# A change to a kernel

A Trainium2 kernel in Tile. Each change is traced through the code before it is run; then its result is given, and at the end why.

## The inputs

From the reference program:

~~~python
D_MODEL = 1024
BATCH = 1
SEQ = 1024
DEPTH = 2
N_MIXERS = 2
GRID_W = 64
Q_BLOCK = 128
EPS = 1e-6
A_HEAD_DIM = 64
A_N_HEADS = D_MODEL // (2 * A_HEAD_DIM)
A_ROT = A_HEAD_DIM // 4
ROPE_THETA_1D = 500000.0
B_HEAD_DIM = 128
B_N_HEADS = D_MODEL // B_HEAD_DIM
B_N_KV = max(1, B_N_HEADS // 4)
B_GROUP = B_N_HEADS // B_N_KV
ROPE_THETA_AXIAL = 10000.0
D_FF = -(-8 * D_MODEL // (3 * 256)) * 256
N_A_LAYERS = (DEPTH + 1) // 2
N_B_LAYERS = DEPTH // 2
kernel_name = "hybrid_diffattn_axialgqa_adaln_encoder"
_drawn_inputs = setup_inputs
def setup_inputs(seed: int = 0) -> dict:
    key = jax.random.key(seed)
    ks = jax.random.split(key, 24)
    f32 = jnp.float32
    D = D_MODEL
    nrm = lambda k, shape, s: jax.random.normal(k, shape, f32) * s
    b_qkv_out = B_N_HEADS * B_HEAD_DIM + 2 * B_N_KV * B_HEAD_DIM
    return {
        "x": nrm(ks[0], (BATCH, SEQ, D), 1.0),
        "c": nrm(ks[1], (BATCH, D), 1.0),
        "ada_w": nrm(ks[2], (DEPTH, D, 6 * D), 0.5 * D ** -0.5),
        "ada_b": nrm(ks[3], (DEPTH, 6 * D), 0.01),
        "norm1_g": 1.0 + nrm(ks[4], (DEPTH, D), 0.02),
        "norm2_g": 1.0 + nrm(ks[5], (DEPTH, D), 0.02),
        "a_w_qkv": nrm(ks[6], (N_A_LAYERS, D, 3 * D), D ** -0.5),
        "a_w_o": nrm(ks[7], (N_A_LAYERS, D, D), D ** -0.5),
        "a_lam_q1": nrm(ks[8], (N_A_LAYERS, A_HEAD_DIM), 0.1),
        "a_lam_k1": nrm(ks[9], (N_A_LAYERS, A_HEAD_DIM), 0.1),
        "a_lam_q2": nrm(ks[10], (N_A_LAYERS, A_HEAD_DIM), 0.1),
        "a_lam_k2": nrm(ks[11], (N_A_LAYERS, A_HEAD_DIM), 0.1),
        "a_subln_g": 1.0 + nrm(ks[12], (N_A_LAYERS, 2 * A_HEAD_DIM), 0.02),
        "b_w_qkv": nrm(ks[13], (N_B_LAYERS, D, b_qkv_out), D ** -0.5),
        "b_w_o": nrm(ks[14], (N_B_LAYERS, B_N_HEADS * B_HEAD_DIM, D), (B_N_HEADS * B_HEAD_DIM) ** -0.5),
        "b_qnorm_g": 1.0 + nrm(ks[15], (N_B_LAYERS, B_HEAD_DIM), 0.02),
        "b_knorm_g": 1.0 + nrm(ks[16], (N_B_LAYERS, B_HEAD_DIM), 0.02),
        "f_w_in": nrm(ks[17], (DEPTH, D, 2 * D_FF), D ** -0.5),
        "f_w_out": nrm(ks[18], (DEPTH, D_FF, D), D_FF ** -0.5),
        "final_g": 1.0 + nrm(ks[19], (D,), 0.02),
    }
def setup_inputs(seed=0):
    import zlib
    import numpy as np
    out = dict(_drawn_inputs(seed))
    spreads = {}
    factors = {'ada_b': 3.309,
     'norm1_g': 8.0,
     'norm2_g': 6.912,
     'a_lam_q1': 6.535,
     'a_lam_k1': 8.0,
     'a_lam_q2': 64.0,
     'a_subln_g': 8.0,
     'b_qnorm_g': 8.0,
     'b_knorm_g': 8.0,
     'final_g': 8.307,
     'a_lam_k2': 8.0}
    for name, (base, spread) in spreads.items():
        noise = np.random.default_rng([zlib.crc32(name.encode()), seed]).standard_normal(out[name].shape)
        drawn = base * np.exp(spread * noise) if base else spread * noise
        out[name] = __import__('jax').numpy.asarray(drawn.astype(out[name].dtype))
    for name, factor in factors.items():
        out[name] = (out[name] * factor).astype(out[name].dtype)
    return out
~~~

## The kernel

This version passes the check below. Parts that the changes do not touch are left out, as marked.

~~~python
import numpy as np
import concourse.bass as bass
import concourse.tile as tile
from concourse import mybir
from concourse.masks import make_identity
F32 = mybir.dt.float32
F32R = mybir.dt.float32r
AF = mybir.ActivationFunctionType
ALU = mybir.AluOpType
AX = mybir.AxisListType
P = 128
S = 1024
D = 1024
KT = 8
NF = 22
CH = 512
EPS = 1e-6
WAHEAD = 150
SAHEAD = 60
L1_STEP = 2.6
FMAX = 3.40281e38
PSUM = bass.MemoryType.PSUM
C_ADAB = 0
C_N1 = 96
C_N2 = 112
C_FG = 128
C_C = 136
C_SUB = 144
C_QG = 145
C_KG = 146
C_LAM = 148
C_END = C_LAM
SH_A = [i ^ 8 if i < 16 else i for i in range(32)]
SH_B = [i ^ 16 for i in range(32)]
class Trunk:
    def __init__(self, tc, a, out):
        self.tc, self.nc, self.a, self.out = tc, tc.nc, a, out
        self.cnt = 0
        self.wlo = None
    def nm(self, s):
        self.cnt += 1
        return f"{s}_{self.cnt}"
    def t(self, pool, tag, shape=None, dt=F32):
        return pool.tile(list(shape or [P, S]), dt, tag=tag, name=self.nm(tag))
    def hslot(self, dt=F32R):
        return self.t(self.hp, "h", [P, CH], dt)
    def hpair(self):
        return (self.hslot(), self.hslot())
    def bank(self, tag):
        return self.t(self.banks[tag], tag, [P, CH])
    def weights(self, src, n=S, dst=None, raw=None):
        nc = self.nc
        if raw is None:
            raw = self.t(self.wp, "wraw")
        nc.sync.dma_start(out=raw[:, :n], in_=src)
        if dst is None:
            dst = self.t(self.wp, "whi", dt=F32R), self.t(self.wp, "wlo", dt=F32R)
        hi, lo = dst
        with self.tc.high_priority(offset=WAHEAD):
            self.split(hi[:, :n], lo[:, :n], raw[:, :n], self.wlo)
        return hi, lo
    def split(self, hi, lo, src, eng=None):
        self.nc.scalar.copy(out=hi, in_=src)
        (eng or self.nc.vector).tensor_tensor(out=lo, in0=src, in1=hi.bitcast(F32), op=ALU.subtract)
    def mm3(self, ps, w, xs, n, w0=0, first=True, last=True):
        whi, wlo = w
        mm = self.nc.tensor.matmul
        for k in range(n):
            ws = slice((w0 + k) * P, (w0 + k + 1) * P)
            xh, xl = xs[k]
            mm(ps, lhsT=whi[:, ws], rhs=xh, start=first and k == 0, stop=False)
            mm(ps, lhsT=whi[:, ws], rhs=xl, start=False, stop=False)
            mm(ps, lhsT=wlo[:, ws], rhs=xh, start=False, stop=last and k == n - 1)
    def ada_steps(self, layer, j, dst, pool, tag, apool):
        nc = self.nc
        box = {}
        def step(kt):
            w = self.t(pool, tag)
            nc.sync.dma_start(out=w, in_=self.a["ada_w"][layer, kt * P:(kt + 1) * P, j * D:(j + 1) * D])
            if kt == 0:
                box["acc"] = self.t(apool, "acc")
            if pool is self.wp:
                dst = box["acc"] if kt == 0 else w
                nc.scalar.activation(out=dst, in_=w, func=AF.Copy, scale=self.cond[:, kt:kt + 1])
                if kt:
                    nc.gpsimd.tensor_tensor(out=box["acc"], in0=box["acc"], in1=w, op=ALU.add)
            else:
                self.ada_acc(box["acc"], w, kt)
        def fin():
            ps = self.bank("M")
            self.rowsum(ps, box["acc"], 8)
            self.ada_out(ps, dst, layer, j, 0, 8)
        return [lambda kt=kt: step(kt) for kt in range(8)] + [fin]
    def ada_acc(self, acc, w, kt):
        sc = self.cond[:, kt:kt + 1]
        if kt == 0:
            self.nc.vector.tensor_scalar(out=acc, in0=w, scalar1=sc, scalar2=None, op0=ALU.mult)
        else:
            self.nc.vector.scalar_tensor_tensor(out=acc, in0=w, scalar=sc, in1=acc, op0=ALU.mult, op1=ALU.add)
    def ada_out(self, ps, dst, layer, j, d0, n):
        b = C_ADAB + layer * 48 + j * 8 + d0
        self.nc.vector.tensor_tensor(out=dst[:, d0:d0 + n], in0=ps[:, :n], in1=self.sm[:, b:b + n], op=ALU.add)
    def make_a(self, dst, g_col, scale):
        self.nc.vector.scalar_tensor_tensor(out=dst, in0=scale, scalar=1.0, in1=g_col, op0=ALU.add, op1=ALU.mult)
    def norm_acc(self, pool, x, d, box, eng=None, n=CH):
        nc = self.nc
        sq = self.t(pool, "sq" if d else "sqa", [P, CH])
        nc.scalar.activation(out=sq[:, :n], in_=x, func=AF.Square)
        if d == 0:
            box["sq"] = sq
        else:
            (eng or nc.gpsimd).tensor_tensor(out=box["sq"][:, :n], in0=box["sq"][:, :n], in1=sq[:, :n], op=ALU.add)
    def rowsum(self, ps, sq, n=4):
        for i in range(n):
            self.nc.tensor.matmul(ps[:, i:i + 1], lhsT=sq[:, i * P:(i + 1) * P], rhs=self.ones[:, 0:1], start=True, stop=True)
    def bcast(self, ps, r, n=4):
        nc = self.nc
        hi = self.t(self.sp, "rhi", [P, 4], F32R)
        lo = self.t(self.sp, "rlo", [P, 4], F32R)
        nc.vector.tensor_copy(out=hi[:, :n], in_=r)
        nc.vector.tensor_tensor(out=lo[:, :n], in0=r, in1=hi[:, :n].bitcast(F32), op=ALU.subtract)
        for i in range(n):
            o = ps[:, i * P:(i + 1) * P]
            nc.tensor.matmul(o, lhsT=hi[:, i:i + 1].to_broadcast([P, P]), rhs=self.identr, start=True, stop=False)
            nc.tensor.matmul(o, lhsT=lo[:, i:i + 1].to_broadcast([P, P]), rhs=self.identr, start=False, stop=True)
    def norm_rb(self, sq, n=4):
        nc = self.nc
        ps = self.bank("A")
        self.rowsum(ps, sq, n)
        v = self.t(self.sp, "v8", [P, 4])
        nc.vector.tensor_scalar(out=v[:, :n], in0=ps[:, :n], scalar1=1.0 / D, scalar2=EPS, op0=ALU.mult, op1=ALU.add)
        r = self.t(self.sp, "r8", [P, 4])
        nc.gpsimd.tensor_tensor(out=r[:, :n], in0=v[:, :n], in1=self.nhalf[:, :n], op=ALU.pow)
        self.bcast(ps, r[:, :n], n)
        return ps
    def norm_apply(self, pool, xs, rb, av, bv, hs):
        nc = self.nc
        def step(d):
            u = self.t(pool, "nt", [P, CH])
            b = bv[:, d:d + 1]
            nc.vector.scalar_tensor_tensor(out=u, in0=xs[d], scalar=av[:, d:d + 1], in1=rb, op0=ALU.mult, op1=ALU.mult)
            hi, lo = hs[d] = self.hpair()
            nc.scalar.activation(out=hi, in_=u, func=AF.Identity, bias=b, scale=1.0)
            nc.vector.scalar_tensor_tensor(out=lo, in0=u, scalar=b, in1=hi.bitcast(F32), op0=ALU.add, op1=ALU.subtract)
        return [lambda d=d: step(d) for d in range(KT)]
    def rope(self, pool, tag, z, cos, sin, mask, out, eng=None):
        nc = self.nc
        sh = self.t(pool, tag)
        nc.vector.stream_shuffle(sh, z, mask)
        eng = eng or nc.vector
        nc.gpsimd.tensor_tensor(out=z, in0=z, in1=cos, op=ALU.mult)
        eng.tensor_tensor(out=sh, in0=sh, in1=sin, op=ALU.mult)
        eng.tensor_tensor(out=out, in0=z, in1=sh, op=ALU.add)
    def split_halves(self, q):
        r = []
        for c in range(2):
            hl = self.hpair()
            self.split(hl[0], hl[1], q[:, c * CH:(c + 1) * CH])
            r.append(hl)
        return r
# ... lines 161 to 186 left out
    def v_natural(self, vp, vt):
        nc = self.nc
        hi = self.t(vp, "v", dt=F32R)
        lo = self.t(vp, "v", dt=F32R)
        for half in range(2):
            ps = self.bank("T")
            for i in range(4):
                k = half * 4 + i
                nc.tensor.transpose(ps[:, i * P:(i + 1) * P], vt[:, k * P:(k + 1) * P], self.ident)
            cs = slice(half * CH, half * CH + CH)
            self.split(hi[:, cs], lo[:, cs], ps)
        return hi, lo
    def p_tiles(self, pp):
        return [(self.t(pp, "pt", [P, 4, 256], F32R), self.t(pp, "pt", [P, 4, 256], F32R)) for _ in range(2)]
    def p_transpose(self, w, pt, qb):
        nc = self.nc
        for half in range(2):
# ... lines 204 to 209 left out
            self.split(hi[:, :, qb * P:(qb + 1) * P], lo[:, :, qb * P:(qb + 1) * P], src)
    def av(self, v, pt, ps):
        mm = self.nc.tensor.matmul
        vh, vl = v
        for k in range(KT):
            ks = slice(k * P, (k + 1) * P)
            hi, lo = pt[k // 4][0][:, k % 4, :], pt[k // 4][1][:, k % 4, :]
            mm(ps, lhsT=vh[:, ks], rhs=hi, start=(k == 0), stop=False)
            mm(ps, lhsT=vl[:, ks], rhs=hi, start=False, stop=False)
            mm(ps, lhsT=vh[:, ks], rhs=lo, start=False, stop=(k == KT - 1))
    def attention(self, units, fills, part1, part2, after, depth=2):
        st = [part1(*un) for un in units[:depth]]
        late = None
# ... lines 223 to 236 left out
    def run(self):
        tc, nc, a = self.tc, self.nc, self.a
        with tc.tile_pool(name="cp", bufs=1) as cp, tc.tile_pool(name="sp", bufs=2) as sp, \
                tc.tile_pool(name="wp", bufs=2) as wp, \
                tc.tile_pool(name="hp", bufs=50) as hp, \
                tc.tile_pool(name="pss", bufs=2, space=PSUM) as pss, \
                tc.tile_pool(name="pst", bufs=2, space=PSUM) as pst, \
                tc.tile_pool(name="psa", bufs=1, space=PSUM) as psa, \
                tc.tile_pool(name="psm", bufs=1, space=PSUM) as psm:
            self.cp, self.sp, self.wp, self.hp, self.pss = cp, sp, wp, hp, pss
            self.banks = {"T": pst, "A": psa, "M": psm}
            sm = self.sm = cp.tile([P, C_END], F32, name="sm")
            nc.sync.dma_start(out=sm, in_=a["small"])
            self.ident = cp.tile([P, P], F32, name="ident")
            make_identity(nc, self.ident)
            self.identr = cp.tile([P, P], F32R, name="identr")
            nc.vector.tensor_copy(out=self.identr, in_=self.ident)
            self.ones = cp.tile([P, 1], F32, name="ones")
            nc.vector.memset(self.ones, 1.0)
            self.nhalf = cp.tile([P, 8], F32, name="nhalf")
            nc.vector.memset(self.nhalf, -0.5)
            self.cond = cp.tile([P, 8], F32, name="cond")
            nc.scalar.activation(out=self.cond, in_=sm[:, C_C:C_C + 8], func=AF.Silu)
            self.mods = [[cp.tile([P, 8], F32, name=f"mod{i}_{j}") for j in range(6)] for i in range(2)]
            self.avec = [[cp.tile([P, 8], F32, name=f"a{i}_{j}") for j in range(2)] for i in range(2)]
            o_dram = [self.dram(f"o{i}") for i in range(2)]
            x_dram = self.dram("xs")
            hs, proj0 = self.start()
            ow = self.layer0_attn(hs, proj0, o_dram[0])
            hs = self.ffn(0, ow, x_dram)
            ow = self.layer1_attn(hs, o_dram[1], x_dram)
            self.ffn(1, ow, None)
    def dram(self, name):
        return self.tc.dram_tile([KT, P, S], F32, name=name)
    def start(self):
        nc, a = self.nc, self.a
        m, av = self.mods[0], self.avec[0][0]
        hs = [[None] * KT, [None] * KT]
        S0, S1 = self.t(self.pss, "S"), self.t(self.pss, "S")
        accs = [[S0[:, :CH], S0[:, CH:]], [S1[:, :CH], S1[:, CH:]], [self.bank("T"), None]]
        with self.tc.tile_pool(name="st", bufs=2) as st, self.tc.tile_pool(name="stx", bufs=4) as stx, \
                self.tc.tile_pool(name="stw", bufs=1) as stw, \
                self.tc.tile_pool(name="sta", bufs=4) as sta:
# ... lines 280 to 295 left out
            def norm(c, rows):
                for d in range(KT):
                    ps = self.bank("AT"[d % 2])
                    for i in range(4):
                        nc.tensor.transpose(ps[:, i * P:(i + 1) * P], rows[i][:, d * P:(d + 1) * P], self.ident)
                    xs[c][d] = self.hslot(F32)
                    nc.scalar.copy(out=xs[c][d], in_=ps)
            def load_ada(q):
                for j in (1, 0):
                    aq[q, j] = w = self.t(sta, "aq", [P, 8, 256])
                    c0 = j * D + q * 256
                    nc.sync.dma_start(out=w, in_=a["ada_w"][0, :, c0:c0 + 256].rearrange("(k p) n -> p k n", p=P))
# ... lines 308 to 351 left out
        self.w0 = ws[2]
        return hs, accs
    def lam(self, tp):
        nc, cp, sm = self.nc, self.cp, self.sm
        raw = self.t(tp, "tmp")
# ... lines 357 to 360 left out
        s = cp.tile([P, 2], F32, name="lams")
        nc.vector.tensor_reduce(out=s, in_=pr, op=ALU.add, axis=AX.X)
        e = cp.tile([P, 2], F32, name="lame")
        nc.scalar.activation(out=e, in_=s, func=AF.Exp)
        lam = cp.tile([P, 4], F32, name="lam")
# ... lines 366 to 375 left out
        self.subg = cp.tile([P, 1], F32, name="subg")
        nc.vector.tensor_scalar(out=self.subg, in0=sm[:, C_SUB:C_SUB + 1], scalar1=0.8, scalar2=None, op0=ALU.mult)
    def layer0_attn(self, hs, tiles, od):
        nc, tc, a = self.nc, self.tc, self.a
        m = self.mods[0]
        self.wlo = nc.gpsimd
        with tc.tile_pool(name="a_tab", bufs=1, reuse_waits="tile") as tab, \
                tc.tile_pool(name="a_v", bufs=2, reuse_waits="tile") as vp, \
                tc.tile_pool(name="a_tmp", bufs=3, reuse_waits="tile") as tp, \
                tc.tile_pool(name="a_e", bufs=5, reuse_waits="tile") as ep, \
                tc.tile_pool(name="a_p", bufs=6, reuse_waits="tile") as pp:
# ... lines 387 to 392 left out
            def rope_fin(h, i, z):
                self.rope(tp, "tmp", z, cos, sin, SH_A, z, nc.gpsimd if h else None)
                ready[h, i] = self.pack_k(z) if i else self.pack_q(z)
            def evac(i, z, c, ps):
                nc.scalar.activation(out=z[:, c * CH:(c + 1) * CH], in_=ps, func=AF.Copy, scale=0.125 if i == 0 else 1.0)
            def qkv_steps(h):
                box = {}
                def mm(i, c):
                    if c == 0:
                        box["w"] = self.weights(a["wqkvA"][h * 3 + i])
                        box["z"] = self.t(tab, "vz") if i == 2 else self.t(tp, "tmp")
                    ps = self.bank("M")
                    self.mm3(ps, box["w"], hs[c], KT)
                    evac(i, box["z"], c, ps)
                    if c == 1:
                        if i < 2:
                            rope_fin(h, i, box["z"])
                        else:
                            vt[h] = box["z"]
                return [lambda i=i, c=c: mm(i, c) for i in range(3) for c in range(2)]
# ... lines 413 to 416 left out
                        tiles[i][c] = self.bank("M")
# ... lines 418 to 423 left out
            vs = {0: self.v_natural(vp, vt[0])}
            ada = []
            for j in (2, 4, 3):
                ada += self.ada_steps(0, j, m[j], self.wp, "wraw", tab)
            fills = []
            wo = self.wo = OutProj(self, a["woA"], od, a["xT"], m[2])
            for h in range(8):
                f = qkv_steps(h + 1) if h < 7 else wo.part_a()
                e = ada[h * 4:(h + 1) * 4]
                for u in range(8):
# ... lines 434 to 437 left out
            def part1(h, u):
                if u % 4 == 0:
                    s4[h, u // 4] = self.t(self.sp, "s4", [P, 4])
                return self.diff_scores(ready[h, 0], ready[h, 1], u, ep, s4[h, u // 4])
            def part2(h, u, w):
                if u % 2 == 0:
                    pts[0] = self.p_tiles(pp)
                self.p_transpose(w, pts[0], u % 2)
# ... lines 446 to 482 left out
        with self.tc.high_priority(offset=SAHEAD):
# ... lines 484 to 488 left out
        nc, sp = self.nc, self.sp
        o = self.t(tp, "tmp")
        nc.scalar.copy(out=o[:, :CH], in_=ps)
# ... lines 492 to 509 left out
    def layer1_attn(self, hs, od, xsrc):
        nc, tc, a = self.nc, self.tc, self.a
        m = self.mods[1]
        with tc.tile_pool(name="b_tab", bufs=1, reuse_waits="tile") as tab, \
                tc.tile_pool(name="b_v", bufs=2, reuse_waits="tile") as vp, \
                tc.tile_pool(name="b_tmp", bufs=4, reuse_waits="tile") as tp, \
                tc.tile_pool(name="b_e", bufs=3, reuse_waits="tile") as ep, \
                tc.tile_pool(name="b_p", bufs=6, reuse_waits="tile") as pp:
# ... lines 518 to 520 left out
            ks, vs, qs, vt = {}, {}, {}, {}
            def steps(idx, kind, n, reload=False, bank=None):
                box = {}
                def mm(c):
# ... lines 525 to 541 left out
                    if c == 1:
                        fin()
                def fin():
                    if kind == "v":
                        vt[n] = box["z"]
                        return
                    ps = self.bank("M")
                    self.rowsum(ps, box["sq"], 8)
                    ss = self.t(self.sp, "qss", [P, 8])
                    nc.vector.tensor_scalar(out=ss, in0=ps[:, :8], scalar1=1.0 / 128, scalar2=EPS, op0=ALU.mult, op1=ALU.add)
                    r = self.t(self.sp, "qr", [P, 8])
                    nc.gpsimd.tensor_tensor(out=r, in0=ss, in1=self.nhalf, op=ALU.pow)
                    q = box["sq"]
                    self.rope(ep, "e", box["z"], cos, sin, SH_B, q)
                    if kind == "k":
                        for c in range(2):
                            rb = self.bank("M")
                            self.bcast(rb, r[:, c * 4:c * 4 + 4])
                            cs = slice(c * CH, c * CH + CH)
                            nc.vector.tensor_tensor(out=q[:, cs], in0=q[:, cs], in1=rb, op=ALU.mult)
                        ks[n] = self.split_halves(q)
                    else:
                        nc.vector.tensor_scalar(out=r, in0=r, scalar1=128.0 ** -0.5, scalar2=None, op0=ALU.mult)
                        qs[n] = (self.split_halves(q), r)
# ... lines 566 to 580 left out
            for i, f in enumerate(proj):
                fills[int(i * L1_STEP)].append(f)
            p0 = int(17 * L1_STEP) + 1
            for i, f in enumerate(wo.part_a()):
                fills[p0 + i * (64 - p0) // 16].append(f)
            units = [(h, u) for h in range(8) for u in range(8)]
            pts = {}
            def part1(h, u):
                return self.gqa_scores(qs[h], ks[h // 4], u, ep)
            def part2(h, u, w):
                if u % 2 == 0:
                    pts[0] = self.p_tiles(pp)
                self.p_transpose(w, pts[0], u % 2)
# ... lines 594 to 613 left out
        ps = self.t(self.pss, "S")
# ... lines 615 to 622 left out
        sm = self.t(self.sp, "sum1", [P, 1])
        with self.tc.high_priority(offset=SAHEAD):
# ... lines 625 to 630 left out
    def ffn(self, layer, wo, xdst):
        nc, tc, a = self.nc, self.tc, self.a
        m = self.mods[layer]
        gate2 = m[5]
        groups = [range(0, 6), range(6, 12), range(12, 17), range(17, 22)]
        with tc.tile_pool(name="n1", bufs=2, reuse_waits="tile") as npool, \
                tc.tile_pool(name="gp", bufs=24, reuse_waits="tile") as gp, \
                tc.tile_pool(name="gf", bufs=2, reuse_waits="tile") as gfp, \
                tc.tile_pool(name="gfa", bufs=1, reuse_waits="tile") as gfa, \
                tc.tile_pool(name="aw", bufs=2, reuse_waits="tile") as awp:
            self.make_a(self.avec[layer][1], self.sm[:, C_N2 + layer * 8:C_N2 + layer * 8 + 8], m[4])
            hs = [None, None]
            xs = wo.xs
            hs = [[None] * KT, [None] * KT]
            todo = []
            for c in range(2):
                sq = wo.part_b(npool, gp, c, todo)
                todo = self.norm_apply(npool, xs[c], self.norm_rb(sq), self.avec[layer][1], m[3], hs[c])
            for s in todo:
                s()
            ada = []
            if layer == 0:
                for i, j in ((0, 5), (1, 1), (1, 0), (1, 2), (1, 4), (1, 3), (1, 5)):
                    ada += self.ada_steps(i, j, self.mods[i][j], awp, "aw", gfa)
            na = 0
            for gi, fs in enumerate(groups):
                gs = [[], []]
                lead = 2 if gi == 0 else 0
                for c in range(2 if lead else 0):
                    for f in fs[:lead]:
                        self.ffn_in(layer, f, c, self.w_in(layer, f), hs, gs, gp, gfp)
                for f in fs[lead:]:
                    w = self.w_in(layer, f)
                    for c in range(2):
                        self.ffn_in(layer, f, c, w, hs, gs, gp, gfp)
                    want = min((f + 1) * len(ada) // 20, len(ada))
                    while na < want:
                        ada[na]()
                        na += 1
                last = gi == len(groups) - 1
                src = lambda d: self.weights(a["w_out"][layer, d, :, fs[0] * P:(fs[-1] + 1) * P], len(fs) * P)
                if not last:
                    for d in range(KT):
                        w = src(d)
                        for c in range(2):
                            self.ffn_out(w, gs[c], d, gate2, xs[c][d])
                    continue
                if layer == 0:
                    self.make_a(self.avec[1][0], self.sm[:, C_N1 + 8:C_N1 + 16], self.mods[1][1])
                hn = [[None] * KT, [None] * KT]
                todo = [lambda: None] * KT
                parts = [(0, 0, CH), (1, 0, CH)] if layer == 0 else [(0, 0, CH), (1, 0, CH // 2), (1, CH // 2, CH)]
                for c, n0, n1 in parts:
                    box = {}
                    n = n1 - n0
                    xc = [x[:, n0:n1] for x in xs[c]]
                    gc = [(hi[:, n0:n1], lo[:, n0:n1]) for hi, lo in gs[c]]
                    cs = slice(c * CH + n0, c * CH + n1)
                    for d in range(KT):
                        self.ffn_out(src(d), gc, d, gate2, xc[d], n)
                        if layer == 0:
                            nc.sync.dma_start(out=xdst[d, :, cs], in_=xc[d])
                        self.norm_acc(npool, xc[d], d, box, nc.vector if layer and d == KT - 1 else None, n)
                        if todo:
                            todo.pop(0)()
                    rb = self.norm_rb(box["sq"], n // P)
                    if layer == 0:
                        todo = self.norm_apply(npool, xs[c], rb, self.avec[1][0], self.mods[1][0], hn[c])
                    else:
                        todo = [lambda d=d, n=n, cs=cs, rb=rb, x=xc[d]: self.final(npool, x, rb, d, n, cs) for d in range(KT)]
                for s in todo:
                    s()
        return hn
    def final(self, pool, x, rb, d, n, cs):
        t = self.t(pool, "nt", [P, CH])
        self.nc.vector.scalar_tensor_tensor(out=t[:, :n], in0=x, scalar=self.sm[:, C_FG + d:C_FG + d + 1], in1=rb[:, :n], op0=ALU.mult, op1=ALU.mult)
        self.nc.sync.dma_start(out=self.out[d, :, cs], in_=t[:, :n])
    def w_in(self, layer, f):
        return [self.weights(self.a["w_in"][layer, 2 * f + i]) for i in range(2)]
    def ffn_in(self, layer, f, c, w, hs, gs, gp, gfp):
        nc = self.nc
        ps = self.t(self.pss, "S")
        for i in range(2):
            self.mm3(ps[:, i * CH:(i + 1) * CH], w[i], hs[c], KT)
        g = self.t(gfp, "gf", [P, CH])
        hi, lo = self.t(gp, "g", [P, CH], F32R), self.t(gp, "g", [P, CH], F32R)
        nc.scalar.activation(out=g, in_=ps[:, :CH], func=AF.Silu)
        nc.vector.tensor_tensor(out=g, in0=g, in1=ps[:, CH:], op=ALU.mult)
        self.split(hi, lo, g)
        gs[c].append((hi, lo))
    def ffn_out(self, w, gs, d, gate2, x, n=CH):
        ps = self.bank(("T", "T", "M")[d % 3])[:, :n]
        self.mm3(ps, w, gs, len(gs))
        self.nc.vector.scalar_tensor_tensor(out=x, in0=ps, scalar=gate2[:, d:d + 1], in1=x, op0=ALU.mult, op1=ALU.add)
class OutProj:
    def __init__(self, tr, w, od, xsrc, gate):
        self.tr, self.w, self.od, self.xsrc, self.gate = tr, w, od, xsrc, gate
        self.xs = [[None] * KT, [None] * KT]
        self.os = [[None] * 8, [None] * 8]
    def store(self, h, c, o):
        tr = self.tr
        if h < 7:
            tr.nc.sync.dma_start(out=self.od[h, :, c * CH:(c + 1) * CH], in_=o)
        else:
            self.os[c][h] = tr.hpair()
            tr.split(*self.os[c][h], o)
    def load(self, h):
        tr = self.tr
        f = tr.t(tr.wp, "wraw")
        tr.nc.sync.dma_start(out=f, in_=self.od[h])
        for c in range(2):
            self.os[c][h] = tr.hpair()
            tr.split(*self.os[c][h], f[:, c * CH:(c + 1) * CH])
    def acc(self, w, c, d, h0, n):
        tr = self.tr
        ps = tr.bank("M" if h0 == 0 else ("T", "T", "M")[d % 3])
        tr.mm3(ps, w, self.os[c][h0:h0 + n], n)
        x = self.xs[c][d]
        tr.nc.vector.scalar_tensor_tensor(out=x, in0=ps, scalar=self.gate[:, d:d + 1], in1=x, op0=ALU.mult, op1=ALU.add)
    def part_a(self):
        tr = self.tr
        def step(d, c):
            if c == 0:
                if d == 0:
                    for h in range(4):
                        self.load(h)
                if d in (2, 3):
                    self.load(d + 2)
                self.wa = tr.weights(self.w[d, :, :CH], CH)
            self.xs[c][d] = tr.hslot(F32)
            tr.nc.sync.dma_start(out=self.xs[c][d], in_=self.xsrc[d, :, c * CH:(c + 1) * CH])
            self.acc(self.wa, c, d, 0, 4)
        return [lambda d=d, c=c: step(d, c) for d in range(KT) for c in range(2)]
    def part_b(self, npool, gp, c, todo):
        tr = self.tr
        if c == 0:
            self.ws = []
            for d in range(KT):
                dst = tr.t(gp, "g", [P, CH], F32R), tr.t(gp, "g", [P, CH], F32R)
                self.ws.append(tr.weights(self.w[d, :, CH:], CH, dst))
        box = {}
        for d in range(KT):
            self.acc(self.ws[d], c, d, 4, 4)
            tr.norm_acc(npool, self.xs[c][d], d, box)
            if todo:
                todo.pop(0)()
        return box["sq"]
def _tiles(w):
    k, n = w.shape
    return w.reshape(k // P, P, n // P, P).transpose(2, 1, 0, 3).reshape(n // P, P, k)
def _rope_tables():
    f32 = np.float32
    def angles(pos, half, theta):
        freqs = (f32(theta) ** (-np.arange(half, dtype=f32) / f32(half))).astype(f32)
        ang = pos.astype(f32)[:, None] * freqs[None, :]
        return np.cos(ang).astype(f32).T, np.sin(ang).astype(f32).T
    t = np.arange(S)
    ta = np.zeros((2, P, S), f32)
    ta[0] = 1.0
    c, s = angles(t, 8, 500000.0)
    for b in (0, 64):
        ta[0, b:b + 8] = c
        ta[0, b + 8:b + 16] = c
        ta[1, b:b + 8] = -s
        ta[1, b + 8:b + 16] = s
    tb = np.zeros((2, P, S), f32)
    for half, pos in ((0, t // 64), (1, t % 64)):
        c, s = angles(pos, 32, 10000.0)
        for q in range(2):
            b = half * 64 + q * 32
            tb[0, b:b + 16] = c[q * 16:q * 16 + 16]
            tb[0, b + 16:b + 32] = c[q * 16:q * 16 + 16]
            tb[1, b:b + 16] = -s[q * 16:q * 16 + 16]
            tb[1, b + 16:b + 32] = s[q * 16:q * 16 + 16]
    return ta, tb
def _perm_b():
    p = []
    for half in range(2):
        for q in range(2):
            b = half * 64 + q * 16
            p += list(range(b, b + 16)) + list(range(b + 32, b + 48))
    return np.array(p)
def _pack(inputs):
    g = {k: np.asarray(v) for k, v in inputs.items()}
    f32 = np.float32
    arr = {}
# ... lines 817 to 829 left out
    arr["w_out"] = np.stack([_tiles(g["f_w_out"][i]) for i in range(2)])
    ta, tb = _rope_tables()
    arr["ropeA"], arr["ropeB"] = ta, tb
    sm = np.zeros((P, C_END), f32)
# ... lines 834 to 846 left out
def kernel(**inputs):
# ... lines 848 to 851 left out
    aps = {k: nc.dram_tensor(f"in_{k}", v.shape, mybir.dt.from_np(v.dtype), kind="ExternalInput").ap() for k, v in arrays.items()}
    out = nc.dram_tensor("out_t", (KT, P, S), F32, kind="ExternalOutput").ap()
# ... lines 854 to 859 left out
~~~

## The check

Each version is built for the chip and then run in the instruction-level simulator with its race detector on. The run must end, and the outputs must be finite and agree with the reference within bounds. A version can fail by a data race, a semaphore race, a deadlock, NaN or inf, wrong values, a read of memory that it has not written, or a refusal by the build. The simulator fills memory that was never written with NaN and refuses most reads of bytes that still belong to an earlier tile. Tile gives a tile its slot at its first write; tiles of one tag take their slots in the order in which the code first writes them, while other ready work may be reordered; a deadlock over slots is found when the kernel is built.

## Change 1, to the kernel above

~~~diff
--- before.py
+++ after.py
@@ -15,7 +15,11 @@
 NF = 22
 CH = 512
 EPS = 1e-6
-WAHEAD = 150
+WAHEAD = 60
+FT = 8
+LEAD = 2
+RP = 4
+RAW = 5
 SAHEAD = 60
 L1_STEP = 2.6
 FMAX = 3.40281e38
@@ -91,6 +95,23 @@
             self.rowsum(ps, box["acc"], 8)
             self.ada_out(ps, dst, layer, j, 0, 8)
         return [lambda kt=kt: step(kt) for kt in range(8)] + [fin]
+    def ada_half(self, layer, j, dst, pool, half):
+        nc = self.nc
+        box = {}
+        c0 = j * D + half * CH
+        def step(kt):
+            w = self.w_tile(self.a["ada_w"][layer, kt * P:(kt + 1) * P, c0:c0 + CH])
+            if kt == 0:
+                box["acc"] = self.t(pool, "acc", [P, CH])
+            acc = box["acc"]
+            nc.scalar.activation(out=w if kt else acc, in_=w, func=AF.Copy, scale=self.cond[:, kt:kt + 1])
+            if kt:
+                nc.gpsimd.tensor_tensor(out=acc, in0=acc, in1=w, op=ALU.add)
+        def fin():
+            ps = self.bank("M")
+            self.rowsum(ps, box["acc"], 4)
+            self.ada_out(ps, dst, layer, j, 4 * half, 4)
+        return [lambda kt=kt: step(kt) for kt in range(8)] + [fin]
     def ada_acc(self, acc, w, kt):
         sc = self.cond[:, kt:kt + 1]
         if kt == 0:
@@ -104,7 +125,7 @@
         self.nc.vector.scalar_tensor_tensor(out=dst, in0=scale, scalar=1.0, in1=g_col, op0=ALU.add, op1=ALU.mult)
     def norm_acc(self, pool, x, d, box, eng=None, n=CH):
         nc = self.nc
-        sq = self.t(pool, "sq" if d else "sqa", [P, CH])
+        sq = self.t(pool, "ft", [P, CH])
         nc.scalar.activation(out=sq[:, :n], in_=x, func=AF.Square)
         if d == 0:
             box["sq"] = sq
@@ -136,7 +157,7 @@
     def norm_apply(self, pool, xs, rb, av, bv, hs):
         nc = self.nc
         def step(d):
-            u = self.t(pool, "nt", [P, CH])
+            u = self.t(pool, "ft", [P, CH])
             b = bv[:, d:d + 1]
             nc.vector.scalar_tensor_tensor(out=u, in0=xs[d], scalar=av[:, d:d + 1], in1=rb, op0=ALU.mult, op1=ALU.mult)
             hi, lo = hs[d] = self.hpair()
@@ -237,13 +258,12 @@
     def run(self):
         tc, nc, a = self.tc, self.nc, self.a
         with tc.tile_pool(name="cp", bufs=1) as cp, tc.tile_pool(name="sp", bufs=2) as sp, \
-                tc.tile_pool(name="wp", bufs=2) as wp, \
                 tc.tile_pool(name="hp", bufs=50) as hp, \
                 tc.tile_pool(name="pss", bufs=2, space=PSUM) as pss, \
                 tc.tile_pool(name="pst", bufs=2, space=PSUM) as pst, \
                 tc.tile_pool(name="psa", bufs=1, space=PSUM) as psa, \
                 tc.tile_pool(name="psm", bufs=1, space=PSUM) as psm:
-            self.cp, self.sp, self.wp, self.hp, self.pss = cp, sp, wp, hp, pss
+            self.cp, self.sp, self.hp, self.pss = cp, sp, hp, pss
             self.banks = {"T": pst, "A": psa, "M": psm}
             sm = self.sm = cp.tile([P, C_END], F32, name="sm")
             nc.sync.dma_start(out=sm, in_=a["small"])
@@ -261,10 +281,12 @@
             self.avec = [[cp.tile([P, 8], F32, name=f"a{i}_{j}") for j in range(2)] for i in range(2)]
             o_dram = [self.dram(f"o{i}") for i in range(2)]
             x_dram = self.dram("xs")
-            hs, proj0 = self.start()
-            ow = self.layer0_attn(hs, proj0, o_dram[0])
+            with tc.tile_pool(name="wp0", bufs=2) as self.wp:
+                hs, proj0 = self.start()
+                ow = self.layer0_attn(hs, proj0, o_dram[0])
             hs = self.ffn(0, ow, x_dram)
-            ow = self.layer1_attn(hs, o_dram[1], x_dram)
+            with tc.tile_pool(name="wp1", bufs=2, reuse_waits="tile") as self.wp:
+                ow = self.layer1_attn(hs, o_dram[1], x_dram)
             self.ffn(1, ow, None)
     def dram(self, name):
         return self.tc.dram_tile([KT, P, S], F32, name=name)
@@ -423,13 +445,13 @@
                     vt[0] = z
             vs = {0: self.v_natural(vp, vt[0])}
             ada = []
-            for j in (2, 4, 3):
+            for j in (2, 4, 3, 5):
                 ada += self.ada_steps(0, j, m[j], self.wp, "wraw", tab)
             fills = []
             wo = self.wo = OutProj(self, a["woA"], od, a["xT"], m[2])
             for h in range(8):
                 f = qkv_steps(h + 1) if h < 7 else wo.part_a()
-                e = ada[h * 4:(h + 1) * 4]
+                e = ada[h * 36 // 7:(h + 1) * 36 // 7]
                 for u in range(8):
                     n, k = len(f), len(e)
                     fills.append(f[-(-u * n // 8):-(-(u + 1) * n // 8)] + e[u * k // 8:(u + 1) * k // 8])
@@ -580,6 +602,11 @@
             fills = [[] for _ in range(64)]
             for i, f in enumerate(proj):
                 fills[int(i * L1_STEP)].append(f)
+            ada = []
+            for j in (2, 4, 3, 5):
+                ada += self.ada_steps(1, j, m[j], self.wp, "wraw", tab)
+            for i, f in enumerate(ada):
+                fills[4 + i * 44 // 36].append(f)
             p0 = int(17 * L1_STEP) + 1
             for i, f in enumerate(wo.part_a()):
                 fills[p0 + i * (64 - p0) // 16].append(f)
@@ -628,99 +655,227 @@
             nc.vector.reciprocal(out=sm, in_=sm)
         nc.gpsimd.tensor_scalar(out=e, in0=e, scalar1=sm, scalar2=0.0, op0=ALU.mult, op1=ALU.add)
         return e
+    def norm_parts(self, ft, bslot, tmp, xs, rb, av, bv, c, h0, ops):
+        nc = self.nc
+        h1 = {}
+        def h_of(d, h):
+            u = self.t(ft, "ft", [P, CH])
+            nc.vector.scalar_tensor_tensor(out=u, in0=xs[d], scalar=av[:, d:d + 1], in1=rb, op0=ALU.mult, op1=ALU.mult)
+            nc.scalar.activation(out=h, in_=u, func=AF.Identity, bias=bv[:, d:d + 1], scale=1.0)
+            return h
+        def put(i, f, eng=None):
+            hi, lo = bslot(), bslot()
+            self.split(hi, lo, f, eng)
+            ops[i].append((hi, lo))
+        def comb(i, a, b, op, eng=None, eng2=None):
+            t = self.t(ft, "ft", [P, CH])
+            (eng or nc.vector).tensor_tensor(out=t, in0=a, in1=b, op=op)
+            return lambda: put(i, t, eng2)
+        def step0(d):
+            h0[d] = h_of(d, bslot(F32))
+            if d < 4:
+                put(2, h0[d])
+            else:
+                comb(4, h0[d], h0[d - 4], ALU.subtract)()
+        def step1(d):
+            e, f = h_of(d, self.t(ft, "ft", [P, CH])), h_of(d + 4, tmp())
+            comb(3, e, f, ALU.subtract)()
+            put(5, f)
+            comb(6, h0[d], e, ALU.add, nc.gpsimd, nc.gpsimd)()
+            h1[d] = f
+        def step2(d):
+            f = h1[d]
+            p1 = comb(1, h0[d], f, ALU.add, nc.gpsimd)
+            p7 = comb(7, h0[d + 4], f, ALU.add)
+            p1()
+            p7()
+        if c == 0:
+            return [lambda d=d: step0(d) for d in (0, 4, 1, 5, 2, 6, 3, 7)]
+        return [lambda d=d: step1(d) for d in range(4)] + [lambda d=d: step2(d) for d in range(4)]
+    def w_tile(self, src):
+        raw = self.t(self.rw, "raw", [P, CH])
+        self.nc.sync.dma_start(out=raw, in_=src)
+        return raw
+    def w_pair(self):
+        return self.t(self.rp, "whi", [P, CH], F32R), self.t(self.rp, "wlo", [P, CH], F32R)
+    def w_split(self, src):
+        hi, lo = self.w_pair()
+        raw = self.w_tile(src)
+        with self.tc.high_priority(offset=WAHEAD):
+            self.split(hi, lo, raw)
+        return hi, lo
+    def w_operands(self, layer, f):
+        raw = {}
+        def blk(i, j):
+            if (i, j) not in raw:
+                raw[i, j] = self.w_tile(self.a["w_in"][layer, 2 * f + i - 1, :, (j - 1) * CH:j * CH])
+            return raw[i, j]
+        comb = {1: (1, 1, 2, 2, ALU.add, False), 2: (2, 1, 2, 2, ALU.add, True), 5: (1, 1, 1, 2, ALU.add, False),
+                6: (2, 1, 1, 1, ALU.subtract, False), 7: (1, 2, 2, 2, ALU.subtract, True)}
+        def get(i):
+            hi, lo = self.w_pair()
+            if i in comb:
+                a, b, c, d, op, last = comb[i]
+                x, y = blk(a, b), blk(c, d)
+                t = x if last else y if i == 6 else self.t(self.rw, "raw", [P, CH])
+                with self.tc.high_priority(offset=WAHEAD):
+                    self.nc.gpsimd.tensor_tensor(out=t, in0=x, in1=y, op=op)
+                    self.split(hi, lo, t)
+            else:
+                x = blk(*{3: (1, 1), 4: (2, 2), 8: (1, 2), 9: (2, 1)}[i])
+                with self.tc.high_priority(offset=WAHEAD):
+                    self.split(hi, lo, x)
+            return hi, lo
+        return get
     def ffn(self, layer, wo, xdst):
         nc, tc, a = self.nc, self.tc, self.a
         m = self.mods[layer]
         gate2 = m[5]
-        groups = [range(0, 6), range(6, 12), range(12, 17), range(17, 22)]
-        with tc.tile_pool(name="n1", bufs=2, reuse_waits="tile") as npool, \
-                tc.tile_pool(name="gp", bufs=24, reuse_waits="tile") as gp, \
-                tc.tile_pool(name="gf", bufs=2, reuse_waits="tile") as gfp, \
-                tc.tile_pool(name="gfa", bufs=1, reuse_waits="tile") as gfa, \
-                tc.tile_pool(name="aw", bufs=2, reuse_waits="tile") as awp:
+        with tc.tile_pool(name="hb", bufs=22, reuse_waits="tile") as hb, \
+                tc.tile_pool(name="gp", bufs=8, reuse_waits="tile") as gp, \
+                tc.tile_pool(name="aa", bufs=1, reuse_waits="tile") as aa, \
+                tc.tile_pool(name="rw", bufs=RAW, reuse_waits="tile") as rw, \
+                tc.tile_pool(name="rp", bufs=RP, reuse_waits="tile") as rp, \
+                tc.tile_pool(name="ft", bufs=FT, reuse_waits="tile") as ft:
+            self.rp, self.rw = rp, rw
             self.make_a(self.avec[layer][1], self.sm[:, C_N2 + layer * 8:C_N2 + layer * 8 + 8], m[4])
-            hs = [None, None]
             xs = wo.xs
-            hs = [[None] * KT, [None] * KT]
+            cnt = [0, 0]
+            def wslot():
+                cnt[0] += 1
+                return self.t(gp, "g", [P, CH], F32R) if cnt[0] <= 8 else self.t(hb, "hb", [P, CH], F32R)
+            def bslot(dt=F32R):
+                cnt[1] += 1
+                n = cnt[1]
+                return self.hslot(dt) if n <= 18 or 24 < n <= 40 else self.t(hb, "hb", [P, CH], dt)
+            ops = {i: [] for i in range(1, 8)}
+            h0 = {}
             todo = []
             for c in range(2):
-                sq = wo.part_b(npool, gp, c, todo)
-                todo = self.norm_apply(npool, xs[c], self.norm_rb(sq), self.avec[layer][1], m[3], hs[c])
+                sq = wo.part_b(ft, wslot, c, todo)
+                todo = self.norm_parts(ft, bslot, lambda: self.t(gp, "g", [P, CH]), xs[c], self.norm_rb(sq), self.avec[layer][1], m[3], c, h0, ops)
             for s in todo:
                 s()
             ada = []
             if layer == 0:
-                for i, j in ((0, 5), (1, 1), (1, 0), (1, 2), (1, 4), (1, 3), (1, 5)):
-                    ada += self.ada_steps(i, j, self.mods[i][j], awp, "aw", gfa)
-            na = 0
-            for gi, fs in enumerate(groups):
-                gs = [[], []]
-                lead = 2 if gi == 0 else 0
-                for c in range(2 if lead else 0):
-                    for f in fs[:lead]:
-                        self.ffn_in(layer, f, c, self.w_in(layer, f), hs, gs, gp, gfp)
-                for f in fs[lead:]:
-                    w = self.w_in(layer, f)
-                    for c in range(2):
-                        self.ffn_in(layer, f, c, w, hs, gs, gp, gfp)
-                    want = min((f + 1) * len(ada) // 20, len(ada))
-                    while na < want:
-                        ada[na]()
-                        na += 1
-                last = gi == len(groups) - 1
-                src = lambda d: self.weights(a["w_out"][layer, d, :, fs[0] * P:(fs[-1] + 1) * P], len(fs) * P)
-                if not last:
-                    for d in range(KT):
-                        w = src(d)
-                        for c in range(2):
-                            self.ffn_out(w, gs[c], d, gate2, xs[c][d])
-                    continue
+                for i, j in ((1, 1), (1, 0)):
+                    for half in range(2):
+                        ada += self.ada_half(i, j, self.mods[i][j], aa, half)
+            gs = [[], []]
+            unit = {}
+            tt = nc.vector.tensor_tensor
+            f_tile = lambda: self.t(ft, "ft", [P, CH])
+            flip = [0]
+            def prod(i, get):
+                n = flip[0] % 7
+                flip[0] += 1
+                if n < 4:
+                    if n % 2 == 0:
+                        unit["S"] = self.t(self.pss, "S")
+                    ps = unit["S"][:, n % 2 * CH:(n % 2 + 1) * CH]
+                else:
+                    ps = self.bank("TTA"[n - 4])
+                self.mm3(ps, get(i), ops[i], 4)
+                return ps
+            def add(t, ps):
+                tt(out=t, in0=t, in1=ps, op=ALU.add)
+            def plain(f, c):
+                get = self.w_operands(layer, f)
+                ps = self.t(self.pss, "S")
+                for h, (i, j) in enumerate((((5, 2), (8, 4)), ((2, 2), (4, 4))) if c == 0 else (((5, 5), (3, 3)), ((2, 5), (9, 3)))):
+                    o = ps[:, h * CH:(h + 1) * CH]
+                    self.mm3(o, get(i[0]), ops[i[1]], 4, last=False)
+                    self.mm3(o, get(j[0]), ops[j[1]], 4, first=False)
+                g = f_tile()
+                nc.scalar.activation(out=g, in_=ps[:, :CH], func=AF.Silu)
+                glu(c, g, ps[:, CH:])
+            def glu(c, x, y):
+                hi, lo = self.t(gp, "g", [P, CH], F32R), self.t(gp, "g", [P, CH], F32R)
+                tt(out=x, in0=x, in1=y, op=ALU.mult)
+                self.split(hi, lo, x)
+                gs[c].append((hi, lo))
+            def fast(f, mid):
+                get = self.w_operands(layer, f)
+                gate1, up1, gate0, up0 = (f_tile() for _ in range(4))
+                nc.scalar.copy(out=gate1, in_=prod(3, get))
+                p = prod(1, get)
+                nc.scalar.copy(out=gate0, in_=p)
+                tt(out=up1, in0=gate1, in1=p, op=ALU.add)
+                mid()
+                p = prod(5, get)
+                tt(out=gate0, in0=gate0, in1=p, op=ALU.subtract)
+                add(gate1, p)
+                nc.scalar.activation(out=gate1, in_=gate1, func=AF.Silu)
+                add(up1, prod(6, get))
+                if ada:
+                    ada.pop(0)()
+                add(gate0, prod(7, get))
+                p = prod(2, get)
+                tt(out=up1, in0=up1, in1=p, op=ALU.subtract)
+                nc.scalar.copy(out=up0, in_=p)
+                p = prod(4, get)
+                add(gate0, p)
+                add(up0, p)
+                if ada:
+                    ada.pop(0)()
+                nc.scalar.activation(out=gate0, in_=gate0, func=AF.Silu)
+                glu(1, gate1, up1)
+                glu(0, gate0, up0)
+            def w_out(p, h):
+                return self.w_split(a["w_out"][layer, p, h])
+            def out(p):
+                cur = [gs[0][:], gs[1][:]]
+                gs[0].clear(), gs[1].clear()
+                def go():
+                    for h in range(4):
+                        w = w_out(p, h)
+                        for d in (2 * h, 2 * h + 1):
+                            for c in range(2):
+                                self.ffn_out(w, cur[c], d, gate2, xs[c][d])
+                return go
+            for c in range(2):
+                for f in range(LEAD):
+                    plain(f, c)
+            pend = out(0)
+            for f in range(LEAD, NF - 1):
+                fast(f, pend or (lambda: None))
+                pend = out(f // 2) if f % 2 else None
+            for c in range(2):
+                plain(NF - 1, c)
+            if layer == 0:
+                self.make_a(self.avec[1][0], self.sm[:, C_N1 + 8:C_N1 + 16], self.mods[1][1])
+            hn = [[None] * KT, [None] * KT]
+            todo = [lambda: None] * KT
+            ws = [w_out(NF // 2 - 1, h) for h in range(4)]
+            parts = [(0, 0, CH), (1, 0, CH)] if layer == 0 else [(0, 0, CH), (1, 0, CH // 2), (1, CH // 2, CH)]
+            for c, n0, n1 in parts:
+                box = {}
+                n = n1 - n0
+                xc = [x[:, n0:n1] for x in xs[c]]
+                gc = [(hi[:, n0:n1], lo[:, n0:n1]) for hi, lo in gs[c]]
+                cs = slice(c * CH + n0, c * CH + n1)
+                for d in range(KT):
+                    self.ffn_out(ws[d // 2], gc, d, gate2, xc[d], n)
+                    if layer == 0:
+                        nc.sync.dma_start(out=xdst[d, :, cs], in_=xc[d])
+                    self.norm_acc(ft, xc[d], d, box, nc.vector if layer and d == KT - 1 else None, n)
+                    if todo:
+                        todo.pop(0)()
+                rb = self.norm_rb(box["sq"], n // P)
                 if layer == 0:
-                    self.make_a(self.avec[1][0], self.sm[:, C_N1 + 8:C_N1 + 16], self.mods[1][1])
-                hn = [[None] * KT, [None] * KT]
-                todo = [lambda: None] * KT
-                parts = [(0, 0, CH), (1, 0, CH)] if layer == 0 else [(0, 0, CH), (1, 0, CH // 2), (1, CH // 2, CH)]
-                for c, n0, n1 in parts:
-                    box = {}
-                    n = n1 - n0
-                    xc = [x[:, n0:n1] for x in xs[c]]
-                    gc = [(hi[:, n0:n1], lo[:, n0:n1]) for hi, lo in gs[c]]
-                    cs = slice(c * CH + n0, c * CH + n1)
-                    for d in range(KT):
-                        self.ffn_out(src(d), gc, d, gate2, xc[d], n)
-                        if layer == 0:
-                            nc.sync.dma_start(out=xdst[d, :, cs], in_=xc[d])
-                        self.norm_acc(npool, xc[d], d, box, nc.vector if layer and d == KT - 1 else None, n)
-                        if todo:
-                            todo.pop(0)()
-                    rb = self.norm_rb(box["sq"], n // P)
-                    if layer == 0:
-                        todo = self.norm_apply(npool, xs[c], rb, self.avec[1][0], self.mods[1][0], hn[c])
-                    else:
-                        todo = [lambda d=d, n=n, cs=cs, rb=rb, x=xc[d]: self.final(npool, x, rb, d, n, cs) for d in range(KT)]
-                for s in todo:
-                    s()
+                    todo = self.norm_apply(ft, xs[c], rb, self.avec[1][0], self.mods[1][0], hn[c])
+                else:
+                    todo = [lambda d=d, n=n, cs=cs, rb=rb, x=xc[d]: self.final(ft, x, rb, d, n, cs) for d in range(KT)]
+            for s in todo:
+                s()
         return hn
     def final(self, pool, x, rb, d, n, cs):
-        t = self.t(pool, "nt", [P, CH])
+        t = self.t(pool, "ft", [P, CH])
         self.nc.vector.scalar_tensor_tensor(out=t[:, :n], in0=x, scalar=self.sm[:, C_FG + d:C_FG + d + 1], in1=rb[:, :n], op0=ALU.mult, op1=ALU.mult)
         self.nc.sync.dma_start(out=self.out[d, :, cs], in_=t[:, :n])
-    def w_in(self, layer, f):
-        return [self.weights(self.a["w_in"][layer, 2 * f + i]) for i in range(2)]
-    def ffn_in(self, layer, f, c, w, hs, gs, gp, gfp):
-        nc = self.nc
-        ps = self.t(self.pss, "S")
-        for i in range(2):
-            self.mm3(ps[:, i * CH:(i + 1) * CH], w[i], hs[c], KT)
-        g = self.t(gfp, "gf", [P, CH])
-        hi, lo = self.t(gp, "g", [P, CH], F32R), self.t(gp, "g", [P, CH], F32R)
-        nc.scalar.activation(out=g, in_=ps[:, :CH], func=AF.Silu)
-        nc.vector.tensor_tensor(out=g, in0=g, in1=ps[:, CH:], op=ALU.mult)
-        self.split(hi, lo, g)
-        gs[c].append((hi, lo))
     def ffn_out(self, w, gs, d, gate2, x, n=CH):
         ps = self.bank(("T", "T", "M")[d % 3])[:, :n]
-        self.mm3(ps, w, gs, len(gs))
+        self.mm3(ps, w, gs, 2, w0=d % 2 * 2)
         self.nc.vector.scalar_tensor_tensor(out=x, in0=ps, scalar=gate2[:, d:d + 1], in1=x, op0=ALU.mult, op1=ALU.add)
 class OutProj:
     def __init__(self, tr, w, od, xsrc, gate):
@@ -761,13 +916,16 @@
             tr.nc.sync.dma_start(out=self.xs[c][d], in_=self.xsrc[d, :, c * CH:(c + 1) * CH])
             self.acc(self.wa, c, d, 0, 4)
         return [lambda d=d, c=c: step(d, c) for d in range(KT) for c in range(2)]
-    def part_b(self, npool, gp, c, todo):
+    def part_b(self, npool, slot, c, todo):
         tr = self.tr
         if c == 0:
             self.ws = []
             for d in range(KT):
-                dst = tr.t(gp, "g", [P, CH], F32R), tr.t(gp, "g", [P, CH], F32R)
-                self.ws.append(tr.weights(self.w[d, :, CH:], CH, dst))
+                dst = slot(), slot()
+                raw = tr.w_tile(self.w[d, :, CH:])
+                with tr.tc.high_priority(offset=WAHEAD):
+                    tr.split(*dst, raw)
+                self.ws.append(dst)
         box = {}
         for d in range(KT):
             self.acc(self.ws[d], c, d, 4, 4)
@@ -827,7 +985,8 @@
     arr["woB"] = _tiles(g["b_w_o"][0])
     wi = np.stack([_tiles(g["f_w_in"][i]) for i in range(2)])
     arr["w_in"] = wi.reshape(2, 2, NF, P, D).transpose(0, 2, 1, 3, 4).reshape(2, 2 * NF, P, D)
-    arr["w_out"] = np.stack([_tiles(g["f_w_out"][i]) for i in range(2)])
+    wo = np.stack([_tiles(g["f_w_out"][i]) for i in range(2)]).reshape(2, 4, 2, P, NF // 2, 2 * P)
+    arr["w_out"] = wo.transpose(0, 4, 1, 3, 2, 5).reshape(2, NF // 2, 4, P, CH)
     ta, tb = _rope_tables()
     arr["ropeA"], arr["ropeB"] = ta, tb
     sm = np.zeros((P, C_END), f32)
~~~

### Trace

**Step 1. Hunks in order.**
- Constants: WAHEAD becomes 60, and FT=8, LEAD=2, RP=4, RAW=5 are new.
- `ada_half`: raw tiles from `rw`, an accumulator in `aa`, bank M, four mod columns.
- `norm_acc`, `norm_apply`, `final`: their tags become "ft".
- `run`: `wp` is split into `wp0` and `wp1`, open only around start/attention. `hp` keeps `bufs=50`.
- Attention: 36 ada steps of four mods are spread as fills in each layer.
- `norm_parts`: builds seven operand sets in `hp`/`hb`, with temporaries in `ft` and `gp`.
- `w_tile`, `w_pair`, `w_split`, `w_operands`: weight quadrants in `rw` (5) and `rp` (4 each of whi and wlo).
- `ffn`: a seven-product scheme, PSUM tags S, T, A, M, output pairs in `gp` (8).
- `ffn_out`: two k-tiles at `w0=d % 2 * 2`.
- `part_b` takes a slot function, and `_pack` relays `w_out`.

**Step 2. Moved `wp` and ada.** After the attention scopes, does anything in `ffn` still use `self.wp`? `part_b` now calls `tr.w_tile`, `w_out` calls `w_split`, and `ada_half` calls `w_tile`. `self.rp, self.rw = rp, rw` stands before `part_b`. No printed line of `ffn` reaches `weights`. Layer 0 mods: 1 and 0 belong to `start` (partly left out); 2, 4, 3, 5 come from the fills. The slice `ada[h * 36 // 7:(h + 1) * 36 // 7]` covers 0:5, 5:10, up to 30:36 at h=6, and is empty at h=7, so all 36 are issued. Layer 1 fills end at 4 + 35*44//36 = 46, below 64. Each mod is written before `make_a` and `gate2` use it.

**Step 3. SBUF space in `ffn`.** hp 50*2048 = 102400; hb 22*2048 = 45056; gp 16384; aa 2048; rw 10240; rp 8*2048 = 16384; ft 16384. The sum is 208896. The usable space is about 208 KiB, leaving about 3,900. cp: sm 592, ident 512, identr 512, ones and nhalf and cond about 96, mods 384, avec 128, and lambda tiles of tens of bytes, about 2.3 KB. sp has small tags of 4 to 32 bytes, two each, about 1.1 KB. The sum fits narrowly, though unseen lines may add a few small tiles.

**Step 4. The algebra.** Write Wij for `blk(i, j)` (i: 1 gate, 2 up; j: k-half), hjc for activations. Operands: ops2 = h1,0; ops4 = h2,0−h1,0; ops3 = h1,1−h2,1; ops5 = h2,1; ops6 = h1,0+h1,1; ops1 = h1,0+h2,1; ops7 = h2,0+h2,1. In `fast`: gate0 = M1−M5+M7+M4, gate1 = M3+M5, up1 = M3+M1+M6−M2, up0 = M2+M4. These are Strassen's formulas, correct. In-place weights: product 6 overwrites W11 after 3, 1, 5 used it; 7 overwrites W12 after 5; 2 overwrites W21 after 6. Product 4 reads the intact W22. `fast` is sound.

**Step 5. `plain`, same in-place rule.** For c=0: (5,2),(8,4) gives W11h1+W12h2. Then (2,2),(4,4): product 2 overwrites W21, and 4 reads W22; right. For c=1: (5,5),(3,3) is right. Then `((2, 5), (9, 3))`: does 9 still find W21? `2: (2, 1, 2, 2, ALU.add, True)` makes `t = x`, the cached tile of block (2,1). `get(9)` then runs `x = blk(...(2, 1))`, which returns `raw[2, 1]` from the dictionary, now holding W21+W22. Up for c=1 becomes (W21+W22)h2 + (W21+W22)(h1−h2) = (W21+W22)h1, instead of W21h1+W22h2. This is finite and ordered but wrong, in f = 0, 1, 21 of both layers. It would fail the values if the program ran.

**Step 6. Operand slots, by hand.** `bslot` sends call n to `hp` for `n <= 18 or 24 < n <= 40`, and otherwise to `hb`.
- c=0: each step0(d) makes three calls (h0, hi, lo), in order 0,4,1,5,2,6,3,7: n=1..24. h0 falls at n=1,4,7,10,13,16 (hp) and 19, 22 (hb: h0[3], h0[7]).
- c=1: step1(d) makes six calls: n=25..30, 31..36, 37..42, 43..48. step2(d) makes four: n=49..52, 53..56, 57..60, 61..64.
- hp receives 18+16 = 34 beside 16 `xs`, exactly 50. Old `os` pairs free 16 slots after `part_a` and 16 after `part_b`, matching the 18 and 16.
- hb receives 64−34 = 30, after eight `wslot` tiles (the first eight of sixteen go to `gp`).

**Step 7. Do 30 fit in 22 slots of `hb`?** The eight weight tiles end with the c=1 pass of `part_b` and release. Then n=19..24 hold 6, n=41..48 make 14, n=49..56 make 22. Next, n=57 and 58 (ops[1][2]) need release of h0[3] and h0[7], whose last readers are the combs of step2(3). Those write `ft`, not `hb`, so at best two slots come free. n=59 and 60 (ops[7][2]) and n=61..64 (ops[1][3], ops[7][3]) then remain. Permanent operands in `hb` number 30−2 = 28 against 22. The six freed h0 slots lie in `hp`, and no later call with n>40 goes there.

**Step 8. Could some operand in `hb` be released early?** The live ones are ops2[3], ops4[3], ops3[3], ops5[3], ops6[2], ops6[3], and the ops1/ops7 already made. ops2, 3, 4, 5 are read last in `plain(NF - 1, c)`; ops6, 1 and 7 last in `fast(20)`. `fast(2)` already computes `prod(1, get)` with `self.mm3(ps, get(i), ops[i], 4)`, which reads ops[1][3], n=61, behind the blocked slots. Later products use the same PSUM tags S, T, A and the same `rp` and `gp` tags, first written in code order, so `fast(20)` cannot pass `fast(2)`. The releases wait for products that wait for the releases. Reordering of ready work does not break this cycle; it is present in layer 0.

**Step 9. Remaining places.** `w_out` packing: element [p, h, row, (d in pair, k in pair, col)] gives column offset (d%2)*256 + k*128 + col, matching `w0 = d % 2 * 2`. `rp`: the final `ws` holds four pairs in four slots. `gs` pairs: `out` captures four pairs, and eight `gp` slots suffice until `mid` runs `go`, before the next `glu`. For `rw`, `w_operands` makes six tiles in each `fast`, with t1 released after its split before the sixth (W21), so five serve for these. GpSimd operands (`w`, combs, h0) are all SBUF; VectorE takes one PSUM input per instruction.

**Step 10. Weighing.** Two faults stand. The `hb` over-subscription, 28 lasting tiles in 22 slots, holds on every schedule and is met when slots are allocated at build. The overwritten W21 in `plain` for c=1 would give wrong values only in a program that runs. The forecast is a deadlock over slots of tag "hb" found at build.

Verdict before the run: it deadlocks (chance of passing: 2 in 100).

### Result

The version deadlocked.

~~~text
DeadlockException: Deadlock detected!
Tile hb_1615_7495 (needed by I-7497, InstTensorCopy from kernel.py::67) is waiting for a slot of tag 'hb' of pool 'hb' (bufs=22); all of that tag's slots are held by hb_1537_7315, hb_1538_7316, hb_1544_7342, hb_1545_7343, hb_1585_7435, hb_1586_7436, hb_1592_7449, hb_1593_7450, hb_1594_7453, hb_1595_7454, hb_1597_7459, hb_1598_7460, hb_1601_7467, hb_1602_7468, hb_1603_7471, hb_1604_7472, hb_1607_7479, hb_1608_7480, hb_1609_7483, hb_1610_7484, hb_1613_7491, hb_1614_7492.
Tile raw_1774_8234 (needed by I-8235, InstDMACopy from kernel.py::697) is waiting for a slot of tag 'raw' of pool 'rw' (bufs=5); all of that tag's slots are held by raw_1762_8169, raw_1765_8188, raw_1766_8190, raw_1770_8211, raw_1771_8213.
Tile whi_1763_8186 (needed by I-8192, InstTensorCopy from kernel.py::67) is waiting for a slot of tag 'whi' of pool 'rp' (bufs=4); all of that tag's slots are held by whi_1699_7867, whi_1736_8065, whi_1742_8090, whi_1760_8167.
Tile S_1759_8166 (needed by I-8173, InstMatmult from kernel.py::75) is waiting for a slot of tag 'S' of pool 'pss' (bufs=2); all of that tag's slots are held by S_1695_7847, S_1731_8041.
If the tiles on a line above must be live at the same time, raise bufs= for their tag or give some of them another tag.
  line 1013, in kernel: with tile.TileContext(nc, schedule_with_timeline_sim=True) as tc:
~~~

## Trying a fix

Steps 7 and 8 found it: `hb_1615_7495` is call n=59, and the 22 holders are the four pairs' halves left from n=19..24 plus n=41..58. The `raw`, `whi` and `S` lines follow. `bslot` must use the six freed `hp` slots; step 5's overwritten quadrant is mended too.

~~~diff
--- before.py
+++ after.py
@@ -748,5 +748,5 @@
                 cnt[1] += 1
                 n = cnt[1]
-                return self.hslot(dt) if n <= 18 or 24 < n <= 40 else self.t(hb, "hb", [P, CH], dt)
+                return self.hslot(dt) if n <= 18 or 24 < n <= 40 or 56 < n <= 62 else self.t(hb, "hb", [P, CH], dt)
             ops = {i: [] for i in range(1, 8)}
             h0 = {}
@@ -783,5 +783,5 @@
                 get = self.w_operands(layer, f)
                 ps = self.t(self.pss, "S")
-                for h, (i, j) in enumerate((((5, 2), (8, 4)), ((2, 2), (4, 4))) if c == 0 else (((5, 5), (3, 3)), ((2, 5), (9, 3)))):
+                for h, (i, j) in enumerate((((5, 2), (8, 4)), ((2, 2), (4, 4))) if c == 0 else (((5, 5), (3, 3)), ((9, 3), (2, 5)))):
                     o = ps[:, h * CH:(h + 1) * CH]
                     self.mm3(o, get(i[0]), ops[i[1]], 4, last=False)
~~~

Calls 49 to 56 fill `hb` to 22. Calls 57 to 62 take the six `hp` slots of h0[0], h0[4], h0[1], h0[5], h0[2], h0[6], and 63 and 64 take those of h0[3] and h0[7]. All are read before their reuse in code order, and no space is added. Product 9 now reads block (2, 1) before product 2 overwrites it. The risk is a later fault that the deadlock hid, likely in layer 1 space or left-out lines. Chance of passing: 77 in 100.

The patched version passed the check.

The run confirms that both edits together pass; neither was tested alone, and the patched version was not run on a chip. It cures the slot fault: pool sizes and the seven products stay, and no printed part of the change is given up. The cause's "the four pairs' halves left from n=19..24" is wrong: four tiles are left, the hi and lo of two pairs, ops2[3] and ops4[3].

## Why change 1 failed

The deciding rule is that a tile's first write needs a free slot of its tag, in code order, and a slot comes free only after its tile's last access. The first half is the check's; the second is how Tile releases tiles.

Before the change "hb" did not exist: `ffn` kept 32 tiles of `hs` and 16 of `xs` in "hp", 48 of 50, and no weight tile was cached and overwritten.

On a chip. The build stops while the instructions are being ordered, so no program exists and nothing reaches a chip.

The trace in hindsight. Right cause. Step 7 decided it: 28 lasting operands against 22 slots; step 8 closed the cycle. Its count that two more slots come free agrees with call 59 being the first to wait.

Step 6 is loose: "Old `os` pairs free 16 slots after `part_a` and 16 after `part_b`, matching the 18 and 16". Sixteen does not match 18; the 18 is 50 − 16 `xs` − 16 remaining `os`.

Step 5's second fault was not reached by the first run, and no run shows it alone. The code bears it out, and the patched version lacks it, having `((9, 3), (2, 5))`. The narrow space sum in step 3 is settled by that version, which keeps the pool sizes. No deciding step rested on left-out lines.

To carry over. When a change routes operands between two pools by a call counter, count the tiles of each tag that must be live at the same time and compare with `bufs`, checking where each freed temporary's slot lies. When a cached tile is overwritten in place, check every order in which its users are called.
